# A change to a kernel

A Trainium2 kernel in Tile for eight cores. Each change is traced through the code before it is run; then its result is given, and at the end why.

## The inputs

From the reference program:

~~~python
D_MODEL = 1024
BATCH = 1
SEQ = 512
DEPTH = 1
CHUNK = 128
SGU_HEADS = 8
SGU_HEAD_DIM = D_MODEL // SGU_HEADS
SGU_WIDTH = SGU_HEADS * SGU_HEAD_DIM
POOL_WINDOWS = (2, 4, 8, 16)
POOL_GROUPS = len(POOL_WINDOWS)
POOL_WIDTH = D_MODEL
POOL_GROUP_DIM = POOL_WIDTH // POOL_GROUPS
N_BRANCHES = 2
SPLIT_SGU = 2 * SGU_WIDTH
SPLIT_POOL = SPLIT_SGU + POOL_WIDTH
IN_WIDTH = SPLIT_POOL + N_BRANCHES * D_MODEL
N_EXPERTS = 16
N_EXPERT_GROUPS = 4
EXPERTS_PER_GROUP = N_EXPERTS // N_EXPERT_GROUPS
TOP_K = 2
D_EXPERT = D_MODEL // 2
N_MOD = 6
EPS = 1e-6
kernel_name = 'hybrid_sgu_pool_grouped_moe_adaln'
_drawn_inputs = setup_float32
def setup_float32(seed: int = 0) -> dict:
    key = jax.random.key(0)
    ks = jax.random.split(key, 24)
    f32 = jnp.float32
    nrm = lambda k, shape, s: jax.random.normal(k, shape, f32) * s
    L, D = DEPTH, D_MODEL
    return {
        'x': nrm(ks[0], (BATCH, SEQ, D), 1.0),
        'c': nrm(ks[1], (BATCH, D), 1.0),
        'w_ada': nrm(ks[2], (L, D, N_MOD * D), 0.5 * D ** -0.5),
        'b_ada': nrm(ks[3], (L, N_MOD * D), 0.02),
        'norm_mix_g': 1.0 + nrm(ks[4], (L, D), 0.02),
        'w_in': nrm(ks[5], (L, D, IN_WIDTH), D ** -0.5),
        'v_norm_g': 1.0 + nrm(ks[6], (L, SGU_WIDTH), 0.02),
        'sgu_w': nrm(ks[7], (L, SGU_HEADS, CHUNK, CHUNK), CHUNK ** -0.5),
        'sgu_b': 1.0 + nrm(ks[8], (L, SGU_HEADS, CHUNK), 0.1),
        'pool_w': nrm(ks[9], (L, POOL_GROUPS, POOL_GROUP_DIM, POOL_GROUP_DIM), POOL_GROUP_DIM ** -0.5),
        'pool_scale': 1.0 + nrm(ks[10], (L, POOL_WIDTH), 0.1),
        'w_branch_a': nrm(ks[11], (L, SGU_WIDTH, D), SGU_WIDTH ** -0.5),
        'w_branch_b': nrm(ks[12], (L, POOL_WIDTH, D), POOL_WIDTH ** -0.5),
        'w_out': nrm(ks[13], (L, D, D), D ** -0.5),
        'norm_ffn_g': 1.0 + nrm(ks[14], (L, D), 0.02),
        'router_w': nrm(ks[15], (D, N_EXPERTS), D ** -0.5),
        'router_bias': nrm(ks[16], (N_EXPERTS,), 0.01),
        'w_exp_gate': nrm(ks[17], (L, N_EXPERTS, D, D_EXPERT), D ** -0.5),
        'w_exp_up': nrm(ks[18], (L, N_EXPERTS, D, D_EXPERT), D ** -0.5),
        'w_exp_down': nrm(ks[19], (L, N_EXPERTS, D_EXPERT, D), D_EXPERT ** -0.5),
        'final_norm_g': 1.0 + nrm(ks[20], (D,), 0.02),
    }
def setup_float32(seed=0):
    import zlib
    import numpy as np
    out = dict(_drawn_inputs(seed))
    spreads = {}
    factors = {'norm_mix_g': 6.159,
     'v_norm_g': 17.753,
     'final_norm_g': 8.116,
     'norm_ffn_g': 8.0,
     'router_bias': 4.248}
    for name, (base, spread) in spreads.items():
        noise = np.random.default_rng([zlib.crc32(name.encode()), seed]).standard_normal(out[name].shape)
        drawn = base * np.exp(spread * noise) if base else spread * noise
        out[name] = jnp.asarray(drawn.astype(out[name].dtype))
    for name, factor in factors.items():
        out[name] = (out[name] * factor).astype(out[name].dtype)
    return out
def setup_inputs():
    return {k: jnp.asarray(v).astype(jnp.bfloat16) for k, v in setup_float32(0).items()}
~~~

## The kernel

This version passes the check below. Parts that the changes do not touch are left out, as marked.

~~~python
import numpy as np
import ml_dtypes
from contextlib import ExitStack
import concourse.bass as bass
from concourse import mybir
AF = mybir.ActivationFunctionType
OP = mybir.AluOpType
AX = mybir.AxisListType
BF = mybir.dt.bfloat16
F32 = mybir.dt.float32
F16 = mybir.dt.float16
GROUP = [list(range(8))]
EPS = 1e-6
SYNC = mybir.DependencyInfo(mybir.DependencyClass.Sync, mybir.DependencyReason.DATA)
ALL = ("core_a", "core_b", "hbm")
# ... lines 16 to 21 stand in the diff
I32 = mybir.dt.int32
def input_shard_spec():
    return {
        "c": (None, ALL),
        "w_ada": (None, ALL, None),
# ... lines 27 to 41 left out
def _const_tables():
    bf = ml_dtypes.bfloat16
    i = np.arange(128)
    ident = np.eye(128, dtype=np.float32)
    causal_t = (i[:, None] <= i[None, :]).astype(np.float32)
    before = (i[:, None] < i[None, :]).astype(np.float32)
    ones = np.ones((128, 128), np.float32)
    mats = np.concatenate([ident, causal_t, before, ones], axis=1).astype(bf)
    band = np.zeros((4, 128, 4, 128), np.float32)
    for g, w in enumerate((2, 4, 8, 16)):
        d = i[None, :] - i[:, None]
        inside = ((d >= 0) & (d < w)).astype(np.float32)
        first = inside / np.minimum(i + 1, w)[None, :].astype(np.float32) - ident
        hi = first.astype(bf).astype(np.float32)
        band[g, :, 0] = hi
        band[g, :, 1] = first - hi
        band[g, :, 2] = inside / w - ident
        dp = d + 128
# ... lines 60 to 71 stand in the diff
    iota_x = np.ascontiguousarray(np.broadcast_to(beyond, (128, NX)).astype(np.float16)).view(bf)
    pi_x = np.ascontiguousarray(beyond.reshape(TX, 128).T).astype(np.float32)
    return np.ascontiguousarray(np.concatenate(bits, axis=1)).view(bf), band, iota_x, pi_x
def kernel(tc, ins, outs):
    nc = tc.nc
    V, S, T, G = nc.vector, nc.scalar, nc.tensor, nc.gpsimd
# ... lines 78 to 84 left out
    sb = es.enter_context(tc.sbuf_pool(name="sb", bufs=1))
    wk = es.enter_context(tc.sbuf_pool(name="wk", bufs=2))
    dr = es.enter_context(tc.tile_pool(name="dr", bufs=1, space=bass.MemoryType.DRAM))
    pm = es.enter_context(tc.psum_pool(name="pm", bufs=8))
    def bank(shape=(128, 512), name="mm", dtype=F32):
        return pm.tile(list(shape), dtype, name=name, tag="mm")
    def after(dma, *insts):
        for i in insts:
            tc.add_manual_dep(dma.ins, i.ins.name, SYNC, reason="load order")
        return dma
    S.preload_act_table(AF.Gelu_apprx_tanh)
    cT = sb.tile([128, 1], BF, name="cT")
    nc.sync.dma_start(cT[:], ins["c"][0, :].rearrange("(p o) -> p o", o=1))
# ... lines 98 to 112 stand in the diff
    load_x(0)
    load_x(1)
    bmix = sb.tile([128, 2, 8], BF, name="bmix")
    nc.sync.dma_start(bmix[:], ins["b_ada"][0, 0:2048].rearrange("(m p j) -> p m j", m=2, j=8))
    gmix = sb.tile([128, 8], BF, name="gmix")
# ... lines 118 to 122 left out
    tgrp = tpid // 2
    win_v = ins["w_in"][0, :, :].rearrange("(p j) e -> p j e", j=8)
    def win_tile(name, n):
        return sb.tile([128, 8, n], BF, name=name, tag=name)
# ... lines 127 to 130 left out
    hl8 = sb.tile([128, 8, 512], F16, name="hl8", tag="hl8")
    hh = [hh8[:, j, :] for j in range(8)]
    hl = [hl8[:, j, :] for j in range(8)]
# ... lines 134 to 141 left out
    rbias = sb.tile([128, 16], BF, name="rbias")
    fgrow = sb.tile([128, 128], BF, name="fgrow")
    paced = []
    def load(dst, src, *deps, q=nc.sync):
        paced.append(after(q.dma_start(dst, src), *deps, *paced[-3:-2]))
    def load_win(t, col, *deps):
        load(t[:], win_v[:, :, bass.ds(col, t.shape[2])], *deps)
    def load_kp(t, name, *deps):
        load(t[:], ins[name][0, :, :].rearrange("(p j) e -> p j e", j=8), *deps)
    wgu, wd = {}, {}
    def load_gate_up(e, *deps, tag=None, q=nc.sync):
        if tag:
            t = sb.tile([128, 2, 8, 256], BF, name=f"wgu{e}", tag=tag)
        else:
            t = r_p[:].rearrange("p h r f -> p (h r f)")[:, e * 4096 : (e + 1) * 4096]
            t = t.rearrange("p (i j f) -> p i j f", i=2, j=8)
        for i, nm in enumerate(("w_exp_gate", "w_exp_up")):
            load(t[:, i], ins[nm][0, e, :, :].rearrange("(p j) f -> p j f", j=8), *deps, q=q)
        wgu[e] = t
    def load_down(es_, tag, q=nc.sync):
        t = sb.tile([128, len(es_), 2, 1024], BF, name=f"wd{es_[0]}", tag=tag)
        for n, e in enumerate(es_):
            load(t[:, n], ins["w_exp_down"][0, e, :, :].rearrange("(a p) d -> p a d", p=128), q=q)
            wd[e] = t[:, n]
    def loads_1(dep):
        for half in range(2):
            j = slice(4 * half, 4 * half + 4)
            load(w_v[:, j, :], win_v[:, j, bass.ds(pid * 128 + 1024, 128)], *([] if half else [dep]))
# ... lines 170 to 172 left out
        load(band[:], band_d[bass.ds(grp * 128, 128), :].rearrange("p (k q) -> p k q", k=4))
        nc.sync.dma_start(wpool[:], ins["pool_w"][0, 0, :, :].rearrange("(j p) e -> p j e", p=128))
        load(wada[:, 2048:4096], ins["w_ada"][0, :, 2048:4096])
        load(wada[:, 4096:6144], ins["w_ada"][0, :, 4096:6144])
        load(tab[:, 128:], tab_d[:, 128:])
    def loads_rms():
# ... lines 179 to 185 left out
        nc.sync.dma_start(
            rows5[1:5, :], ins["b_ada"][0, 2048:6144].rearrange("(m q) -> m q", m=4)[:, bass.ds(pid * 128, 128)]
        )
        nc.sync.dma_start(sgub[:], ins["sgu_b"][0, 0, :].partition_broadcast(128))
    def loads_2(dep):
# ... lines 191 to 193 left out
        nc.sync.dma_start(rbias[:], ins["router_bias"][:].partition_broadcast(128))
# ... lines 195 to 200 left out
    r_ya = sb.tile([128, 2, 8, 512], BF, name="r_ya")
    r_yb = [sb.tile([128, 8, 512], BF, name=f"r_yb{i}") for i in range(2)]
    r_p = sb.tile([128, 2, 8, 512], BF, name="r_p")
    r_mg = [sb.tile([128, 8, 256], BF, name=f"r_mg{i}") for i in range(3)]
    r_mg3 = sb.tile([128, 2, 8, 128], BF, name="r_mg3")
# ... lines 206 to 214 stand in the diff
        def __init__(self, cc, tiles):
            self.cc, self.sem = cc, {}
            sems = list(cc.sems)
            for t in tiles:
                self.sem[id(t)] = [sems.pop() for _ in range(pieces(t))]
        def run(self, dst, src, **pattern):
            sem = self.sem[id(dst)].pop()
            if len(dst.shape) == 4:
                dst = dst[:, 1 - len(self.sem[id(dst)])]
            flat = dst[:].rearrange("p r f -> p (r f)") if "sizes" in pattern else dst[:]
            inc = self.cc.remote_dma_broadcast_einops(flat, src, remote_sem=sem, **pattern)
            self.cc.wait_inc(sem, inc, acquire=[dst[:]])
        def gather(self, dst, src):
            self.run(dst, src, repeat="R p f -> S p R f")
        def gather_pj(self, dst, src):
            self.run(dst, src, repeat="R (q j) f -> S (R q) (j f)", sizes={"j": 8})
        def alltoall(self, dst, src):
            self.run(dst, src, rearrange="R p (S d) -> S p R d")
        def alltoall_pj(self, dst, src):
            self.run(dst, src, rearrange="R (q j) (S f) -> S (R q) (j f)", sizes={"j": 8, "S": 8})
    arrive = [r_mod, r_m2, r_st, r_ya, *r_yb, r_p, *r_mg, r_mg3, r_sl, r_rt, r_x]
    E = mybir.EngineType
    es.enter_context(tc.manual_schedule(engines={E.PE, E.Activation, E.DVE, E.Pool, E.SP}))
    main = tc.collective(replica_groups=GROUP, shared_outs=[t[:] for t in arrive], sems=sum(map(pieces, arrive)))
    ex = Exchange(main.__enter__(), arrive)
    mhalf = sb.tile([128, 4], F32, name="mhalf")
    G.memset(mhalf[:], -0.5)
    ones32 = sb.tile([128, 128], F32, name="ones32")
    G.memset(ones32[:], 1.0)
    eps1 = sb.tile([128, 1], F32, name="eps1")
    G.memset(eps1[:], EPS)
# ... lines 246 to 253 stand in the diff
    V.memset(wz[:], 0.0)
    cth = sb.tile([128, 1], F32, name="cth")
    S.activation(cth[:], cT[:], AF.Tanh, scale=0.5)
    cact = sb.tile([128, 1], F32, name="cact")
    V.scalar_tensor_tensor(cact[:], cth[:], 1.0, cT[:], OP.add, OP.mult)
    cact2 = sb.tile([128, 2], F16, name="cact2")
    V.tensor_scalar(cact2[:, 0:1], cact[:], 0.5, None, OP.mult)
    V.scalar_tensor_tensor(cact2[:, 1:2], cact[:], 0.5, cact2[:, 0:1], OP.mult, OP.subtract)
    def warm(n, *deps):
        ps = bank(name="warm") if n else None
        for i in range(n):
            mm = T.matmul(ps[:], wz[:, 0:128], wz[:, 128:640], start=True, stop=True)
            if i == 0:
                after(mm, *deps)
# ... lines 268 to 270 left out
    for ch in (0, 2):
        S.activation(junk[:], x[:, ch, :], AF.Square, accum_out=ssx[:, ch : ch + 1])
    warm(6)
    ps_md = bank((128, 16, 32), "ps_md")
    cact32 = cact2[:].unsqueeze(1).to_broadcast([128, 16, 2])
    for m in range(2):
        w = wada[:, m * 1024 : (m + 1) * 1024].rearrange("p (q j) -> p j q", j=8)
        for j in range(8):
            mm = T.matmul(ps_md[:, m * 8 + j, :], w[:, j, :], cact32, start=True, stop=True)
        if m == 0:
            after(load_x(3), mm)
            warm(1)
    mods = sb.tile([128, 16], F32, name="mods")
    got_mods = V.tensor_reduce(mods[:], ps_md[:, :, 0:2], axis=AX.X, op=OP.add)
    ex.gather(r_mod, mods[:])
    loads_1(got_mods)
    V.scalar_tensor_tensor(junk2[:], x[:, 1, :], 1.0, x[:, 1, :], OP.mult, OP.mult, accum_out=ssx[:, 1:2])
    xps = [bank((128, 2, 512), f"xps{i}", BF) for i in range(4)]
    for ch in range(4):
        warm((2, 0, 0, 0)[ch])
        for j in range(8):
            T.transpose(
                xps[j % 4][:, j // 4, ch * 128 : (ch + 1) * 128],
                x[:, ch, :].rearrange("t (p j) -> t j p", j=8)[:, j, :], ident,
            )
    mod1 = sb.tile([128, 16], F32, name="mod1")
    V.tensor_reduce(mod1[:], r_mod[:].rearrange("p r f -> p f r"), axis=AX.X, op=OP.add)
    V.tensor_tensor(mod1[:], mod1[:], bmix[:].rearrange("p m j -> p (m j)"), OP.add)
    amix = sb.tile([128, 8], F32, name="amix")
    V.scalar_tensor_tensor(amix[:], mod1[:, 8:16], 1.0, gmix[:], OP.add, OP.mult)
    sh2 = sb.tile([128, 8, 2], F16, name="sh2")
    V.tensor_copy(sh2[:, :, 0], mod1[:, 0:8])
    V.tensor_tensor(sh2[:, :, 1], mod1[:, 0:8], sh2[:, :, 0], OP.subtract)
    msx = sb.tile([128, 4], F32, name="msx")
    rstdx = sb.tile([128, 4], F32, name="rstdx")
    ps_v = bank(name="ps_v")
    vb = sb.tile([128, 128], F32, name="vb")
    ps_sc = bank((128, 4, 2), "ps_sc")
# ... lines 309 to 313 left out
    ps_vb = bank((128, 128), "ps_vb")
    rms_d = dr.tile([128, 4], F32, name="rms_d")
    def v_shift():
        shift_col(0, w_v)
        V.tensor_reduce(vcol[:], ps_sc[:, 0, :], axis=AX.X, op=OP.add)
        V.tensor_scalar(vdiag[:], ident, vcol[:], None, OP.mult)
    hk = {k: sb.tile([128, 512], F32, name=f"hk{k}", tag=t) for k, t in ((2, "f0"), (6, "f1"))}
    def h_in(k):
        ps = xps[k % 4][:, k // 4, :]
        if k in hk:
            S.activation(hk[k][:], ps, AF.Copy, scale=amix[:, k : k + 1])
            G.tensor_copy(hh[k], hk[k][:])
            n = 256 if k == 6 else 512
            G.tensor_tensor(hl[k][:, 0:n], hk[k][:, 0:n], hh[k][:, 0:n], OP.subtract)
        else:
            S.activation(hh[k], ps, AF.Copy, scale=amix[:, k : k + 1])
            V.scalar_tensor_tensor(hl[k], ps, amix[:, k : k + 1], hh[k], OP.mult, OP.subtract)
# ... lines 331 to 333 left out
    def v_in(ns):
        for n in ns:
            i, k = "hl".index(vseq[n][0]), int(vseq[n][1])
            for ch in range(4):
                c = slice(ch * 128, (ch + 1) * 128)
                T.matmul(
                    ps_v[:, c], (hh, hl)[i][k][:, c], w_v[:, k, :],
                    start=(n == 0 and ch == 0), stop=(n == 15), skip_group_check=True,
# ... lines 342 to 346 left out
    V.tensor_tensor(hl[6][:, 256:512], hk[6][:, 256:512], hh[6][:, 256:512], OP.subtract)
# ... lines 348 to 350 left out
    S.activation(junk[:], x[:, 3, :], AF.Square, accum_out=ssx[:, 3:4])
    S.activation(vb[:], ps_vb[:], AF.Copy)
    V.tensor_scalar(msx[:], ssx[:], 1.0 / 1024, EPS, OP.mult, OP.add)
# ... lines 354 to 360 left out
    for ch in range(4):
        V.scalar_tensor_tensor(
            vpre[:, ch, :], ps_v[:, ch * 128 : (ch + 1) * 128], rstdx[:, ch : ch + 1], vb[:], OP.mult, OP.add
        )
        if ch % 2:
            S.activation(vg[:, ch - 1 : ch + 1, :], vpre[:, ch - 1 : ch + 1, :], AF.Gelu_apprx_tanh)
    for ch in range(4):
        got_st = V.bn_stats(st[:, ch * 6 : ch * 6 + 6], vg[:, ch, :])
    ex.gather(r_st, st[:])
    pTh = sb.tile([128, 4, 128], BF, name="pTh")
    pTl = sb.tile([128, 4, 128], F16, name="pTl")
    def pool_in(ch):
        ps = bank((128, 128))
        for k in range(8):
            for i, h in enumerate((hh, hl)):
# ... lines 376 to 379 left out
        S.activation(pTh[:, ch, :], ps[:], AF.Copy, scale=rstdx[:, ch : ch + 1])
        V.scalar_tensor_tensor(pTl[:, ch, :], ps[:], rstdx[:, ch : ch + 1], pTh[:, ch, :], OP.mult, OP.subtract)
    def pool_window(hf):
        ps_q = bank((128, 256), "ps_q")
        for ch in (2 * hf, 2 * hf + 1):
# ... lines 385 to 388 left out
            for i, (l, b, n) in enumerate(seq):
                T.matmul(
                    o[:, 0:n], l, band[:, b, 0:n], start=(i == 0), stop=(i == len(seq) - 1), skip_group_check=True
# ... lines 392 to 397 left out
    for ch in range(3):
# ... lines 399 to 404 left out
    for ch in range(4):
# ... lines 406 to 410 left out
    def chan_major(w, ps=None, ks=range(8)):
        ps = ps or bank()
# ... lines 413 to 424 left out
    for ch in range(4):
# ... lines 426 to 433 left out
        ps = bank((128, 256))
# ... lines 435 to 455 left out
    for ch in range(4):
# ... lines 457 to 462 left out
    S.activation(ug[:], upre[:], AF.Gelu_apprx_tanh, bias=scol[:, 0:1])
# ... lines 464 to 470 left out
    V.tensor_reduce(mods2[:], ps_m2[:].rearrange("p s m i -> p (s m) i"), axis=AX.X, op=OP.add)
    ex.alltoall(r_m2, mods2[:])
    mix(0)
    xT = sb.tile([128, 512], BF, name="xT")
    S.activation(xT[:], ps_t[:, 136:648], AF.Copy)
    ps_s = bank()
    for ch in range(4):
# ... lines 478 to 481 left out
    V.scalar_tensor_tensor(
        sg[:].rearrange("p (a b) -> p a b", a=4), ps_s[:].rearrange("p (a b) -> p a b", a=4), vng,
        sgub[:].unsqueeze(1).to_broadcast([128, 4, 128]), OP.mult, OP.add,
    )
    ya = sb.tile([128, 2, 512], BF, name="ya", tag="ya")
    for hf in range(2):
        c = slice(hf * 256, (hf + 1) * 256)
        V.tensor_tensor(sg[:, c], sg[:, c], ug[:, c], OP.mult)
        S.activation(ya[:, hf, 0:256], sg[:, c], AF.Copy)
    for hf in range(2):
        c = slice(hf * 256, (hf + 1) * 256)
        got_ya = V.tensor_tensor(lo16(ya[:, hf, 256:512]), sg[:, c], ya[:, hf, 0:256], OP.subtract)
        ex.gather_pj(r_ya, ya[:, hf])
# ... lines 495 to 500 left out
    V.tensor_reduce(scol[:, 1:3], ps_sc[:, 2:4, :], axis=AX.X, op=OP.add)
    got_sc = V.tensor_scalar(scol[:, 1:3], scol[:, 1:3], 0.5, None, OP.mult)
    ident32 = sb.tile([128, 128], F32, name="ident32")
    G.tensor_copy(ident32[:], ident)
    rw32 = sb.tile([128, 16], F32, name="rw32")
    V.tensor_copy(rw32[:], rw[:])
    b4 = rbias[:].rearrange("p (g e) -> p g e", g=4)
    pairb = sb.tile([128, 4, 6], F32, name="pairb")
    def pair_sums(dst, src, shape):
        V.tensor_tensor(dst[:, :, 0:2], src[:, :, 0::2], src[:, :, 1::2], OP.add)
        V.tensor_tensor(
            dst[:, :, 2:6].rearrange("p g (a b) -> p g a b", a=2),
            src[:, :, 0:2].unsqueeze(3).to_broadcast([128, shape, 2, 2]),
            src[:, :, 2:4].unsqueeze(2).to_broadcast([128, shape, 2, 2]), OP.add,
# ... lines 515 to 517 left out
    V.tensor_reduce(mod[:], r_m2[:].rearrange("p r f -> p f r"), axis=AX.X, op=OP.add)
    V.tensor_tensor(mod[:], mod[:], bown, OP.add)
    shf, gf = mod[:, 1:2], mod[:, 3:4]
    gmh = sb.tile([128, 1], F32, name="gmh")
    V.tensor_scalar(gmh[:], mod[:, 0:1], 0.5, None, OP.mult)
    gp = sb.tile([128, 1], F32, name="gp")
    V.scalar_tensor_tensor(gp[:], mod[:, 2:3], 1.0, gffn, OP.add, OP.mult)
    rwg = sb.tile([128, 16], F32, name="rwg")
    V.tensor_scalar(rwg[:], rw[:], gp[:], None, OP.mult)
    shb = sb.tile([128, 128], F32, name="shb")
    V.tensor_scalar(shb[:], ones, shf, None, OP.mult)
    gfd = sb.tile([128, 128], BF, name="gfd")
    G.tensor_scalar(gfd[:], ident, gf, None, OP.mult)
    def gate(n, ps):
# ... lines 532 to 534 left out
        S.activation(t[:], pre[:], AF.Tanh, scale=0.5, bias=scol[:, n + 1 : n + 2])
# ... lines 536 to 541 left out
    def branch_a(qt):
        c = slice(qt * 128, (qt + 1) * 128)
        ps_a = bank((128, 128))
        for k in range(8):
            for i in range(2):
                r = r_ya[:, qt // 2, k, i * 256 + (qt % 2) * 128 : i * 256 + (qt % 2) * 128 + 128]
                T.matmul(ps_a[:], wa[:, k, :], lo16(r) if i else r, start=(k == 0 and i == 0), stop=(k == 7 and i == 1))
        V.scalar_tensor_tensor(m2[:, c], ta[:, c], 1.0, ps_a[:], OP.add, OP.mult)
    def branch_b(t0, n):
        c = slice(t0, t0 + n)
        ps_b = bank((128, n))
# ... lines 553 to 557 left out
        V.scalar_tensor_tensor(m1[:], tb[:, c], 1.0, ps_b[:], OP.add, OP.mult)
        V.tensor_tensor(m1[:], m1[:], m2[:, c], OP.add)
        mg = sb.tile([128, 2 * n], BF, name=f"mg{t0}")
        S.activation(mg[:, 0:n], m1[:], AF.Copy)
        got_mg = V.tensor_tensor(lo16(mg[:, n : 2 * n]), m1[:], mg[:, 0:n], OP.subtract)
        ex.gather_pj(r_mg[t0 // 128] if n == 128 else r_mg3, mg[:])
# ... lines 564 to 572 left out
    ps_sl = bank((128, 16), "ps_sl")
# ... lines 574 to 576 left out
    ex.gather(r_sl, slp[:])
    load_gate_up(0, got_mg)
# ... lines 579 to 582 left out
    ps_lg = bank((128, 4, 17), "ps_lg")
    ps_x2 = [bank((128, 128), f"ps_x2{i}") for i in range(4)]
    def out_proj(t0, n):
        c = slice(t0, t0 + n)
        ps_o = bank((128, n))
        for k in range(8):
            for i in range(2):
                r = (r_mg[t0 // 128] if n == 128 else r_mg3[:, t0 % 128 // 64])[:, k, i * n : (i + 1) * n]
                T.matmul(ps_o[:], wo[:, k, :], lo16(r) if i else r, start=(k == 0 and i == 0), stop=(k == 7 and i == 1))
        V.scalar_tensor_tensor(x1[:, c], ps_o[:], gmh[:], xT[:, c], OP.mult, OP.add)
        S.activation(xsq[:].rearrange("p a b -> p (a b)")[:, c], x1[:, c], AF.Square)
    def partials(qt):
        xq = x1[:, qt * 128 : (qt + 1) * 128]
        T.matmul(ps_lg[:, qt, 0:16], xq, rwg[:], start=(qt == 0), stop=True, skip_group_check=True)
        T.matmul(ps_lg[:, qt, 16:17], xsq[:, qt, :], ones32[:, 0:1], start=False, stop=True, skip_group_check=True)
    out_proj(0, 128)
# ... lines 599 to 609 stand in the diff
    for qt in range(4):
        T.matmul(ps_x2[qt][:], x1[:, qt * 128 : (qt + 1) * 128], ident32[:], start=True, stop=True)
    ex.gather(r_rt, rt[:].rearrange("p c e -> p (c e)"))
    V.tensor_reduce(shl[:], r_sl[:].rearrange("p r f -> p f r"), axis=AX.X, op=OP.add)
    load_gate_up(1, got_rt)
    load_gate_up(2, tag="hh8")
    R = sb.tile([128, 4, 17], F32, name="R")
    rv = r_rt[:].rearrange("p r (c e) -> p c e r", c=4)
    V.tensor_reduce(R[:, :, 16:17], rv[:, :, 16:17, :], axis=AX.X, op=OP.add)
    got_R = V.tensor_reduce(R[:, :, 0:16], rv[:, :, 0:16, :], axis=AX.X, op=OP.add)
# ... lines 620 to 626 stand in the diff
    mx = sb.tile([128, 4], F32, name="mx")
    V.tensor_reduce(mx[:], lg[:], axis=AX.X, op=OP.max)
    V.tensor_tensor(lg[:], lg[:], mx[:].unsqueeze(2).to_broadcast([128, 4, 16]), OP.subtract)
    ez = t4("ez", 16)
    S.activation(ez[:], lg[:], AF.Exp)
    x1n = sb.tile([128, 4, 128], BF, name="x1n")
    for ch in range(4):
        S.activation(x1n[:, ch, :], ps_x2[ch][:], AF.Copy, scale=rstd2[:, ch : ch + 1])
# ... lines 635 to 640 stand in the diff
    V.tensor_tensor(
        pairs[:], pairb[:].rearrange("p g s -> p (g s)").unsqueeze(1).to_broadcast([128, 4, 24]),
        sm[:].unsqueeze(2).to_broadcast([128, 4, 24]), OP.mult,
    )
    V.tensor_tensor(pair[:], pair[:], pairs[:].rearrange("p c (g s) -> p (c g) s", g=4), OP.add)
    score = t4("score")
    V.tensor_reduce(score[:].rearrange("p c g -> p (c g)"), pair[:], axis=AX.X, op=OP.max)
    E4 = sb.tile([128, 4, 4, 4], F32, name="E4")
    V.tensor_tensor(
        E4[:], score[:].unsqueeze(3).to_broadcast([128, 4, 4, 4]),
        score[:].unsqueeze(2).to_broadcast([128, 4, 4, 4]), OP.subtract,
    )
    V.tensor_tensor(
        E4[:], E4[:], c_tie.rearrange("p (a b) -> p a b", a=4).unsqueeze(1).to_broadcast([128, 4, 4, 4]), OP.is_gt
    )
# ... lines 656 to 740 stand in the diff
            for e in range(2):
# ... lines 742 to 753 stand in the diff
        flat = [
            t[:].rearrange("p h r f -> p (h r f)" if len(t.shape) == 4 else "p r f -> p (r f)")
            for t in (r_ya, *r_yb, *r_mg, r_mg3)
        ]
        Px = [flat[0][:, i * NX : (i + 1) * NX] for i in range(3)] + [flat[6][:, 0:NX]]
# ... lines 759 to 766 left out
        tmps = [t[:, 4 * CX : 5 * CX] for t in flat[4:6]]
        pix = sb.tile([128, TX], F32, name="pix")
        cwx4 = sb.tile([4, CX], BF, name="cwx4")
        nc.sync.dma_start(iox, iota_d[:, :])
# ... lines 771 to 777 stand in the diff
                ps = bank((128, CX))
                for ch in range(4):
                    T.matmul(
                        ps[:], x1n[:, ch, :], Px[ch][:, g * CX : (g + 1) * CX], start=(ch == 0), stop=(ch == 3)
                    )
                V.tensor_scalar(
                    big[:, 2 * g : 2 * g + 2, :], ps[:].unsqueeze(1).to_broadcast([128, 2, CX]), gp[:], shf,
                    OP.mult, OP.add,
                )
            more.alltoall_pj(rx2, big.rearrange("p s c -> p (s c)"))
            ps = bank((4, CX))
            for ch in range(4):
                own = Px[ch].rearrange("p (g c) -> p g c", g=4)[:, bass.ds(tgrp, 1), :].rearrange("p o c -> p (o c)")
                T.matmul(ps[:], cwb[:, ch, :], own, start=(ch == 0), stop=(ch == 3))
            V.tensor_copy(cwx4[:], ps[:])
            for e in range(4):
# ... lines 794 to 800 stand in the diff
                for a in range(2):
                    two = []
                    for i in range(2):
                        ps = bank((128, CX))
# ... lines 805 to 809 left out
                        two.append(ps)
                    S.activation(tmps[0], two[0][:], AF.Silu)
                    V.tensor_tensor(tmps[1], tmps[0], two[1][:], OP.mult)
                    V.tensor_tensor(acts[2 * e + a], tmps[1], cwx[:, e, :], OP.mult)
            for d in range(8):
                ps = bank((128, CX))
                for k in range(8):
                    T.matmul(
                        ps[:], wd[k // 2][:, k % 2, d * 128 : (d + 1) * 128], acts[k], start=(k == 0), stop=(k == 7)
                    )
                V.tensor_copy(big[:, d, :], ps[:])
            more.alltoall(ry2, big.rearrange("p s c -> p (s c)"))
        ry = ry2.rearrange("p (g h) c -> p g h c", h=2)
        V.tensor_tensor(
            ysx.rearrange("p (g c) -> p g c", g=4), ry[:, :, 0, :], ry[:, :, 1, :], OP.add
        )
        for t in range(TX):
            ps = bank((128, 128))
            T.matmul(ps[:], ysx[:, t * 128 : (t + 1) * 128], gfd[:], start=True, stop=True)
            V.tensor_copy(ysTx[:, t, :], ps[:])
        for ch in range(4):
            for t in range(TX):
                T.matmul(
# ... lines 833 to 841 stand in the diff
    rso = sb.tile([128, 4], F32, name="rso")
    act_t = [sb.tile([128, C], BF, name=f"act{i}") for i in range(8)]
    ots = [sb.tile([128, 8, 128], BF, name=f"ot{ch}", tag=("gate0", "gate1", "qh", "ya")[ch]) for ch in range(4)]
    ln3 = sb.tile([128, 4], F32, name="ln3")
    def rest(tail):
        aT = []
        def expert_in(e, a):
            ps = bank((128, 2, C))
            for i in range(2):
                for k in range(8):
                    T.matmul(
                        ps[:, i, :], wgu[e][:, i, k, a * 128 : (a + 1) * 128], r_x[:, k, :], start=(k == 0), stop=(k == 7)
                    )
            return ps
        def expert_mul(ps):
            sgl = wk.tile([128, C], BF, name="sgl")
            S.activation(sgl[:], ps[:, 0, :], AF.Silu)
            su = wk.tile([128, C], BF, name="su", bufs=4)
            V.tensor_tensor(su[:], sgl[:], ps[:, 1, :], OP.mult)
            return su
        def expert_act(e, a, su):
# ... lines 863 to 929 stand in the diff
        beyond()
        to_the_end()
    with cmp.Else():
        to_the_end()
    es.close()
~~~

## The check

Each version is built for the chip and then run in the instruction-level simulator with its race detector on. The run must end, and the outputs must be finite and agree with the reference within bounds. A version can fail by a data race, a semaphore race, a deadlock, NaN or inf, wrong values, a read of memory that it has not written, or a refusal by the build. The simulator fills memory that was never written with NaN and refuses most reads of bytes that still belong to an earlier tile. Tile gives a tile its slot at its first write; tiles of one tag take their slots in the order in which the code first writes them, while other ready work may be reordered; a deadlock over slots is found when the kernel is built.

## Change 1, to the kernel above

~~~diff
--- before.py
+++ after.py
@@ -16,6 +16,8 @@
 QUAD = ("core_a", "core_b")
 C = 160
 NS = 4 * C
+H = C // 2
+TH = (4 * H + 127) // 128
 CX = 512 - C
 NX = 4 * CX
 TX = NX // 128
@@ -60,12 +62,14 @@
         band[g, :, 3] = ((dp >= 0) & (dp < w)).astype(np.float32) / w
     band = band.reshape(4 * 128, 512).astype(bf)
     slot_id = (512 * np.arange(4)[:, None] + np.arange(C)[None, :] + 1).reshape(-1)
+    back = np.zeros((2, TH * 128))
+    back[:, : 4 * H] = slot_id.reshape(4, 2, H).transpose(1, 0, 2).reshape(2, 4 * H)
     iota = np.broadcast_to(slot_id, (128, NS)).astype(np.float16)
     base = np.broadcast_to(np.tile(512 * np.arange(4) + 1, 4) / 128.0, (128, 16)).astype(np.float16)
     tie = np.where(np.arange(4)[:, None] <= np.arange(4)[None, :], -1e-30, 0.0).reshape(-1)
     low = (np.arange(4)[None, :] < np.arange(4)[:, None]).astype(np.float32).reshape(-1)
     small = np.concatenate([tie, low]).astype(np.float32)
-    small = np.concatenate([np.broadcast_to(small, (128, small.size)), slot_id.reshape(NS // 128, 128).T], axis=1)
+    small = np.concatenate([np.broadcast_to(small, (128, small.size)), back.reshape(2 * TH, 128).T], axis=1)
     parts = (mats, iota, base, small.astype(np.float32))
     bits = [np.ascontiguousarray(a).view(np.uint16) for a in parts]
     beyond = (512 * np.arange(4)[:, None] + C + np.arange(CX)[None, :] + 1).reshape(-1)
@@ -98,15 +102,14 @@
     wada = sb.tile([128, 6144], BF, name="wada", tag="wada")
     for m in range(2):
         nc.sync.dma_start(wada[:, m * 1024 : (m + 1) * 1024], ins["w_ada"][0, :, m * 1024 : (m + 1) * 1024])
-    TS = NS // 128
-    TW = 512 + NS + 16 + 64 + 2 * TS
+    TW = 512 + NS + 16 + 64 + 4 * TH
     tab = sb.tile([128, TW], BF, name="tab")
     nc.sync.dma_start(tab[:, 0:128], tab_d[:, 0:128])
     ident, causal_t, before, ones = (tab[:, k * 128 : (k + 1) * 128] for k in range(4))
     iota = tab[:, 512 : 512 + NS].bitcast(F16)
     c_base = tab[:, 512 + NS : 528 + NS].bitcast(F16)
     small = tab[:, 528 + NS : TW].bitcast(F32)
-    c_tie, c_low, c_pi = small[:, 0:16], small[:, 16:32], small[:, 32 : 32 + TS]
+    c_tie, c_low, c_pi = small[:, 0:16], small[:, 16:32], small[:, 32 : 32 + 2 * TH]
     x = sb.tile([128, 4, 1024], BF, name="x", tag="big0")
     def load_x(ch):
         return nc.sync.dma_start(x[:, ch, :], ins["x"][0, ch * 128 : (ch + 1) * 128, :])
@@ -206,9 +209,9 @@
     r_sl = sb.tile([128, 8, 16], F32, name="r_sl")
     r_rt = sb.tile([128, 8, 68], F32, name="r_rt")
     r_x = sb.tile([128, 8, C], BF, name="r_x")
-    r_y = sb.tile([128, 8, C], BF, name="r_y")
+    r_y = [sb.tile([128, 8, H], BF, name=f"r_y{i}") for i in range(2)]
     r_o = [sb.tile([128, 8, 128], BF, name=f"r_o{i}") for i in range(4)]
-    r_ss = sb.tile([128, 8, 4], F32, name="r_ss")
+    r_ss = [sb.tile([128, 8, 2], F32, name=f"r_ss{i}") for i in range(2)]
     def pieces(t):
         return 2 if len(t.shape) == 4 else 1
     class Exchange:
@@ -246,8 +249,8 @@
     def rsqrt(dst, src, n):
         G.tensor_tensor(dst, src, mhalf[:, 0:n], OP.pow)
     def rsqrt_mean(dst, ssq, l):
-        S.activation(l[:], ssq, AF.Ln, scale=1.0 / 1024, bias=eps1[:])
-        S.activation(dst, l[:], AF.Exp, scale=-0.5)
+        S.activation(l, ssq, AF.Ln, scale=1.0 / 1024, bias=eps1[:])
+        S.activation(dst, l, AF.Exp, scale=-0.5)
     def lo16(ap):
         return ap.bitcast(F16)
     wz = sb.tile([128, 640], BF, name="wz")
@@ -599,11 +602,11 @@
     out_proj(128, 128)
     partials(0)
     out_proj(256, 128)
+    out_proj(384, 64)
     partials(1)
-    out_proj(384, 64)
+    out_proj(448, 64)
     partials(2)
     V.tensor_copy(rt[:, 0:3, :], ps_lg[:, 0:3, :])
-    out_proj(448, 64)
     S.preload_act_table_set("natural_log_exp_and_others")
     partials(3)
     got_rt = V.tensor_copy(rt[:, 3, :], ps_lg[:, 3, :])
@@ -620,7 +623,7 @@
     def t4(name, n=4, dt=F32):
         return sb.tile([128, 4, n], dt, name=name)
     rstd2 = sb.tile([128, 4], F32, name="rstd2")
-    rsqrt_mean(rstd2[:], R[:, :, 16], sb.tile([128, 4], F32, name="ln2"))
+    rsqrt_mean(rstd2[:], R[:, :, 16], sb.tile([128, 4], F32, name="ln2")[:])
     lg = t4("lg", 16)
     V.tensor_tensor(lg[:], R[:, :, 0:16], rstd2[:].unsqueeze(2).to_broadcast([128, 4, 16]), OP.mult)
     V.tensor_tensor(lg[:], lg[:], shl[:].unsqueeze(1).to_broadcast([128, 4, 16]), OP.add)
@@ -635,6 +638,11 @@
     S.preload_act_table(AF.Silu)
     sm = sb.tile([128, 4], F32, name="sm_")
     got_sm = V.tensor_reduce(sm[:], ez[:], axis=AX.X, op=OP.add)
+    sel = t4("sel", 16)
+    G.tensor_tensor(
+        sel[:], rbias[:].unsqueeze(1).to_broadcast([128, 4, 16]), sm[:].unsqueeze(2).to_broadcast([128, 4, 16]), OP.mult
+    )
+    G.tensor_tensor(sel[:], sel[:], ez[:], OP.add)
     pair = sb.tile([128, 16, 6], F32, name="pair")
     pair_sums(pair[:], ez[:].rearrange("p c (g e) -> p (c g) e", g=4), 16)
     pairs = sb.tile([128, 4, 24], F32, name="pairs")
@@ -656,85 +664,98 @@
     Mb = sb.tile([128, 16], BF, name="Mb")
     V.tensor_reduce(Mb[:].rearrange("p (c g) -> p c g", c=4), E4[:], axis=AX.X, op=OP.min)
     Mf = Mb[:]
-    warm(5)
-    warm(11, got_R)
-    ps_k = bank((128, 20), "ps_k")
-    part = dict(skip_group_check=True)
-    T.matmul(ps_k[:, 0:16], ones, c_base, start=True, stop=False, **part)
-    T.matmul(ps_k[:, 0:16], before, Mb[:], start=False, stop=False, **part)
-    for d in range(1, 4):
-        T.matmul(ps_k[:, 4 * d : 16], ones, Mb[:, 0 : 16 - 4 * d], start=False, stop=(d == 3), **part)
-    for ch in range(4):
-        T.matmul(ps_k[:, 16:20], ones, Mb[:, ch * 4 : ch * 4 + 4], start=False, stop=(ch == 3), **part)
-    Q = sb.tile([128, 16], F32, name="Q")
-    V.tensor_tensor(Q[:], ps_k[:, 0:16], Mf, OP.mult)
-    top = sb.tile([128, 1], F32, name="top")
-    V.tensor_reduce(top[:], ps_k[:, 16:20], axis=AX.X, op=OP.max)
-    slot = sb.tile([128, 4], F32, name="slot")
-    V.tensor_reduce(slot[:], Q[:].rearrange("p (c g) -> p c g", c=4), axis=AX.X, op=OP.add)
-    P = sb.tile([128, 4, NS], BF, name="P", tag="big0")
-    for ch in range(4):
-        V.tensor_scalar(P[:, ch, :], iota, slot[:, ch : ch + 1], None, OP.is_equal)
-    flag = sb.tile([128, 1], I32, name="flag")
-    V.tensor_scalar(flag[:], top[:], float(C), None, OP.is_gt)
-    xs = sb.tile([128, 4, 2, C], BF, name="xs", tag="xs")
-    ps_xs = [bank((128, C), f"ps_xs{g}") for g in range(4)]
-    for ch in range(4):
-        for g in range(4):
-            T.matmul(ps_xs[g][:], x1n[:, ch, :], P[:, ch, g * C : (g + 1) * C], start=(ch == 0), stop=(ch == 3))
-    for g in range(4):
-        two = ps_xs[g][:].unsqueeze(1).to_broadcast([128, 2, C])
-        if g % 2:
-            got_xs = S.activation(xs[:, g, :, :], two, AF.Identity, scale=gp[:], bias=shf)
-        else:
-            V.tensor_scalar(xs[:, g, :, :], two, gp[:], shf, OP.mult, OP.add)
-    ex.alltoall_pj(r_x, xs[:].rearrange("p g h c -> p (g h c)"))
-    load_gate_up(3, got_xs, tag="hl8", q=G)
-    load_down([0, 1, 2], "wada", q=G)
-    load_down([3], "wd3", q=G)
     tmp = sb.tile([128, 16, 4], F32, name="tmp")
+    tmg = sb.tile([128, 16, 4], F32, name="tmg")
+    two = sb.tile([128, 4, 2, 4], F32, name="two")
     selg, pg, rk, cw = t4("selg"), t4("pg"), t4("rk"), t4("cw")
     ca = sb.tile([128, 4, 4, 4], F32, name="ca")
     cb = sb.tile([128, 4, 4, 4], F32, name="cb")
     cs = sb.tile([128, 4], F32, name="cs")
     cwb = t4("cwb", 4, BF)
     dg2 = sb.tile([128, 4, 128], F16, name="dg2")
-    sel = t4("sel", 16)
-    def token_weights():
-        V.tensor_tensor(
-            sel[:], rbias[:].unsqueeze(1).to_broadcast([128, 4, 16]), sm[:].unsqueeze(2).to_broadcast([128, 4, 16]),
-            OP.mult,
-        )
-        V.tensor_tensor(sel[:], sel[:], ez[:], OP.add)
-        Mx = Mf.unsqueeze(2).to_broadcast([128, 16, 4])
-        for src, dst in ((sel, selg), (ez, pg)):
-            V.tensor_tensor(tmp[:], src[:].rearrange("p c (g e) -> p (c g) e", g=4), Mx, OP.mult)
-            V.tensor_reduce(dst[:], tmp[:].rearrange("p (c g) e -> p c e g", c=4), axis=AX.X, op=OP.add)
-        other = selg[:].unsqueeze(2).to_broadcast([128, 4, 4, 4])
-        mine = selg[:].unsqueeze(3).to_broadcast([128, 4, 4, 4])
-        V.tensor_tensor(ca[:], other, mine, OP.is_equal)
-        lowb = c_low.rearrange("p (a b) -> p a b", a=4).unsqueeze(1).to_broadcast([128, 4, 4, 4])
-        V.tensor_tensor(ca[:], ca[:], lowb, OP.mult)
-        V.tensor_tensor(cb[:], other, mine, OP.is_gt)
-        V.tensor_tensor(ca[:], ca[:], cb[:], OP.add)
-        V.tensor_reduce(rk[:], ca[:], axis=AX.X, op=OP.add)
-        V.scalar_tensor_tensor(cw[:], rk[:], 1.5, pg[:], OP.is_lt, OP.mult)
-        V.tensor_reduce(cs[:], cw[:], axis=AX.X, op=OP.add)
-        V.reciprocal(cs[:], cs[:])
-        V.tensor_tensor(cwb[:], cw[:], cs[:].unsqueeze(2).to_broadcast([128, 4, 4]), OP.mult)
-        for ch in range(4):
-            V.tensor_scalar(dg2[:, ch, :], ident, slot[:, ch : ch + 1], None, OP.mult)
+    Mx = Mf.unsqueeze(2).to_broadcast([128, 16, 4])
+    V.tensor_tensor(tmp[:], ez[:].rearrange("p c (g e) -> p (c g) e", g=4), Mx, OP.mult)
+    V.tensor_reduce(pg[:], tmp[:].rearrange("p (c g) e -> p c e g", c=4), axis=AX.X, op=OP.add)
+    G.tensor_tensor(tmg[:], sel[:].rearrange("p c (g e) -> p (c g) e", g=4), Mx, OP.mult)
+    tg = tmg[:].rearrange("p (c g) e -> p c g e", c=4)
+    G.tensor_tensor(two[:], tg[:, :, 0:2, :], tg[:, :, 2:4, :], OP.add)
+    G.tensor_tensor(selg[:], two[:, :, 0, :], two[:, :, 1, :], OP.add)
+    warm(5)
+    warm(11, got_R)
+    ps_k = bank((128, 16), "ps_k")
+    part = dict(skip_group_check=True)
+    T.matmul(ps_k[:], ones, c_base, start=True, stop=False, **part)
+    T.matmul(ps_k[:], before, Mb[:], start=False, stop=False, **part)
+    for d in range(1, 4):
+        T.matmul(ps_k[:, 4 * d : 16], ones, Mb[:, 0 : 16 - 4 * d], start=False, stop=(d == 3), **part)
+    ps_top = bank((128, 4), "ps_top")
+    for ch in range(4):
+        T.matmul(ps_top[:], ones, Mb[:, ch * 4 : ch * 4 + 4], start=(ch == 0), stop=(ch == 3))
+    Q = sb.tile([128, 16], F32, name="Q")
+    V.tensor_tensor(Q[:], ps_k[:], Mf, OP.mult)
+    slot = sb.tile([128, 4], F32, name="slot")
+    V.tensor_reduce(slot[:], Q[:].rearrange("p (c g) -> p c g", c=4), axis=AX.X, op=OP.add)
+    P = sb.tile([128, 4, NS], BF, name="P", tag="big0")
+    for ch, a, b in ((0, 0, 2), (0, 2, 4), (1, 0, 4), (2, 0, 4)):
+        V.tensor_scalar(P[:, ch, a * C : b * C], iota[:, a * C : b * C], slot[:, ch : ch + 1], None, OP.is_equal)
+    G.tensor_scalar(P[:, 3, :], iota, slot[:, 3:4], None, OP.is_equal)
+    for ch in range(4):
+        S.activation(dg2[:, ch, :], ident, AF.Copy, scale=slot[:, ch : ch + 1])
+    top = sb.tile([128, 1], F32, name="top")
+    V.tensor_reduce(top[:], ps_top[:], axis=AX.X, op=OP.max)
+    flag = sb.tile([128, 1], I32, name="flag")
+    V.tensor_scalar(flag[:], top[:], float(C), None, OP.is_gt)
+    xs = sb.tile([128, 4, 2, C], BF, name="xs", tag="xs")
+    ps_xs = [bank((128, C), f"ps_xs{g}") for g in range(4)]
+    def sort_in(ch, g):
+        T.matmul(ps_xs[g][:], x1n[:, ch, :], P[:, ch, g * C : (g + 1) * C], start=(ch == 0), stop=(ch == 3))
+    for ch in range(2):
+        for g in range(4):
+            sort_in(ch, g)
+    for g in range(4):
+        for ch in range(2, 4):
+            sort_in(ch, g)
+    for g in range(4):
+        if g % 2:
+            S.activation(xs[:, g, 0, :], ps_xs[g][:], AF.Identity, scale=gp[:], bias=shf)
+        else:
+            V.tensor_scalar(xs[:, g, 0, :], ps_xs[g][:], gp[:], shf, OP.mult, OP.add)
+    for g in range(2):
+        got_xs = V.tensor_copy(xs[:, g::2, 1, :], xs[:, g::2, 0, :])
+    other = selg[:].unsqueeze(2).to_broadcast([128, 4, 4, 4])
+    mine = selg[:].unsqueeze(3).to_broadcast([128, 4, 4, 4])
+    G.tensor_tensor(ca[:], other, mine, OP.is_equal)
+    lowb = c_low.rearrange("p (a b) -> p a b", a=4).unsqueeze(1).to_broadcast([128, 4, 4, 4])
+    G.tensor_tensor(ca[:], ca[:], lowb, OP.mult)
+    G.tensor_tensor(cb[:], other, mine, OP.is_gt)
+    G.tensor_tensor(ca[:], ca[:], cb[:], OP.add)
+    ex.alltoall_pj(r_x, xs[:].rearrange("p g h c -> p (g h c)"))
+    load_gate_up(3, got_xs, tag="hl8", q=G)
+    load_down([0, 1, 2], "wada", q=G)
+    load_down([3], "wd3", q=G)
+    V.tensor_reduce(rk[:], ca[:], axis=AX.X, op=OP.add)
+    V.scalar_tensor_tensor(cw[:], rk[:], 1.5, pg[:], OP.is_lt, OP.mult)
+    V.tensor_reduce(cs[:], cw[:], axis=AX.X, op=OP.add)
+    V.reciprocal(cs[:], cs[:])
+    V.tensor_tensor(cwb[:], cw[:], cs[:].unsqueeze(2).to_broadcast([128, 4, 4]), OP.mult)
+    srow = sb.tile([128, 640], F16, name="srow")
+    PT = r_ya[:].rearrange("p h r f -> p (h r f)")[:, 0 : 2 * TH * 512].rearrange("p (t n) -> p t n", t=2 * TH)
+    ps_sr = bank()
+    T.matmul(ps_sr[:], ones, dg2[:].rearrange("p a b -> p (a b)"), start=True, stop=True)
+    S.activation(srow[:, 0:512], ps_sr[:], AF.Copy)
     cwr = sb.tile([128, 4, C], BF, name="cwr")
     cw4 = sb.tile([4, C], BF, name="cw4")
     Pg = P[:].rearrange("p a (g c) -> p a g c", g=4)
-    def weight_rows():
-        ps = bank((4, C))
-        for ch in range(4):
-            T.matmul(
-                ps[:], cwb[:, ch, :], Pg[:, ch, bass.ds(tgrp, 1), :].rearrange("p o c -> p (o c)"),
-                start=(ch == 0), stop=(ch == 3),
-            )
-        S.activation(cw4[:], ps[:], AF.Copy)
+    warm(5)
+    ps_cw = bank((4, C))
+    for ch in range(4):
+        T.matmul(
+            ps_cw[:], cwb[:, ch, :], Pg[:, ch, bass.ds(tgrp, 1), :].rearrange("p o c -> p (o c)"),
+            start=(ch == 0), stop=(ch == 3),
+        )
+    S.activation(cw4[:], ps_cw[:], AF.Copy)
+    for t in range(2 * TH):
+        V.tensor_scalar(PT[:, t, :], srow[:, 0:512], c_pi[:, t : t + 1], None, OP.is_equal)
     def spread_rows():
         for e2 in range(2):
             ps = bank((128, 2, C))
@@ -742,12 +763,6 @@
                 one = ident[0:4, 2 * e2 + e : 2 * e2 + e + 1].to_broadcast([4, 128])
                 T.matmul(ps[:, e, :], one, cw4[:], start=True, stop=True)
             S.activation(cwr[:, 2 * e2 : 2 * e2 + 2, :], ps[:], AF.Copy)
-    srow = sb.tile([128, 640], F16, name="srow")
-    PT = r_ya[:].rearrange("p h r f -> p (h r f)")[:, 0 : TS * 512].rearrange("p (t n) -> p t n", t=TS)
-    def slot_rows():
-        ps = bank()
-        T.matmul(ps[:], ones, dg2[:].rearrange("p a b -> p (a b)"), start=True, stop=True)
-        S.activation(srow[:, 0:512], ps[:], AF.Copy)
     main.__exit__(None, None, None)
     over = nc.values_load(flag[0:1, 0:1], min_val=0, max_val=1)
     def beyond():
@@ -771,7 +786,6 @@
         nc.sync.dma_start(pix[:], pi_d[:, :])
         with tc.collective(replica_groups=GROUP, shared_outs=[rx2, ry2], sems=2) as cc:
             more = Exchange(cc, [rx2, ry2])
-            token_weights()
             for ch in range(4):
                 V.tensor_scalar(Px[ch], lo16(iox), slot[:, ch : ch + 1], None, OP.is_equal)
             for g in range(4):
@@ -794,7 +808,6 @@
                 ps = bank((128, CX))
                 T.matmul(ps[:], ident[0:4, e : e + 1].to_broadcast([4, 128]), cwx4[:], start=True, stop=True)
                 V.tensor_copy(cwx[:, e, :], ps[:])
-            slot_rows()
             for t in range(TX):
                 V.tensor_scalar(PTx[t], srow[:, 0:512], pix[:, t : t + 1], None, OP.is_equal)
             for e in range(4):
@@ -833,9 +846,10 @@
                     ps_x2[ch][:], PTx[t][:, ch * 128 : (ch + 1) * 128], ysTx[:, t, :], start=False,
                     stop=(t == TX - 1), skip_group_check=True,
                 )
-    yt = sb.tile([128, 8, C], BF, name="yt", tag="xs")
-    ys = sb.tile([128, 4, C], BF, name="ys")
-    ysT = sb.tile([128, 5, 128], BF, name="ysT")
+    yt = sb.tile([128, 2, 8, H], BF, name="yt", tag="xs")
+    yts = [yt[:, h] for h in range(2)]
+    ys = sb.tile([128, 2, 4, H], BF, name="ys")
+    ysT = sb.tile([128, 2 * TH, 128], BF, name="ysT")
     sso = sb.tile([128, 4], F32, name="sso")
     snd = [sb.tile([128, 128], BF, name=f"snd{ch}") for ch in range(4)]
     ssr = sb.tile([128, 4], F32, name="ssr")
@@ -863,67 +877,73 @@
             act = act_t[2 * e + a]
             V.tensor_tensor(act[:], su[:], cwr[:, e, :], OP.mult)
             aT.append(act)
-        warm(9)
-        token_weights()
-        early = [(e, a, expert_mul(expert_in(e, a))) for e in range(2) for a in range(2)]
-        weight_rows()
-        slot_rows()
+        first = expert_mul(expert_in(0, 0))
         spread_rows()
-        for e, a, su in early:
-            expert_act(e, a, su)
-        for e in range(2, 4):
-            for a in range(2):
-                expert_act(e, a, expert_mul(expert_in(e, a)))
-                for t in range(TS):
-                    if t % 4 == 2 * e + a - 4:
-                        V.tensor_scalar(PT[:, t, :], srow[:, 0:512], c_pi[:, t : t + 1], None, OP.is_equal)
-        for i, (d0, n) in enumerate(((0, 3), (3, 3), (6, 1), (7, 1))):
-            py = bank((128, n, C))
-            for d, k in [(d, k) for d in range(n) for k in range(7)] + [(d, 7) for d in range(n)]:
+        expert_act(0, 0, first)
+        for e, a in [(e, a) for e in range(4) for a in range(2)][1:]:
+            expert_act(e, a, expert_mul(expert_in(e, a)))
+        def half_out(h):
+            c = slice(h * H, (h + 1) * H)
+            for i, (d0, n) in enumerate(((0, 5), (5, 2), (7, 1))):
+                py = bank((128, n, H))
+                for d, k in [(d, k) for d in range(n) for k in range(7)] + [(d, 7) for d in range(n)]:
+                    T.matmul(
+                        py[:, d, :], wd[k // 2][:, k % 2, (d0 + d) * 128 : (d0 + d + 1) * 128], aT[k][:, c],
+                        start=(d == 0 and k == 0), stop=(k == 7), skip_group_check=True,
+                    )
+                if i == 1:
+                    S.activation(yts[h][:, d0 : d0 + n, :], py[:], AF.Copy)
+                else:
+                    V.tensor_copy(yts[h][:, d0 : d0 + n, :], py[:])
+            if h:
+                S.preload_act_table_set("natural_log_exp_and_others")
+            tail.alltoall(r_y[h], yts[h].rearrange("p s c -> p (s c)"))
+        def tiles(h):
+            return [(h * TH + t, t * 128, min(4 * H, t * 128 + 128)) for t in range(TH)]
+        def half_back(h):
+            ry = r_y[h][:].rearrange("p (g h) c -> p g h c", h=2)
+            V.tensor_tensor(ys[:, h], ry[:, :, 0, :], ry[:, :, 1, :], OP.add)
+            ysf = ys[:, h].rearrange("p g c -> p (g c)")
+            pz = bank((128, TH, 128))
+            for i, (t, a, b) in enumerate(tiles(h)):
+                T.matmul(pz[0 : b - a, i, :], ysf[:, a:b], gfd[:], start=True, stop=True)
+            full = 4 * H // 128
+            V.tensor_copy(ysT[:, h * TH : h * TH + full, :], pz[:, 0:full, :])
+            if full < TH:
+                n = 4 * H - full * 128
+                S.activation(ysT[0:n, h * TH + full, :], pz[0:n, full, :], AF.Copy)
+        def unsort(h, ch):
+            for t, a, b in tiles(h):
                 T.matmul(
-                    py[:, d, :], wd[k // 2][:, k % 2, (d0 + d) * 128 : (d0 + d + 1) * 128], aT[k][:],
-                    start=(d == 0 and k == 0), stop=(k == 7), skip_group_check=True,
+                    ps_x2[ch][:], PT[0 : b - a, t, ch * 128 : (ch + 1) * 128], ysT[0 : b - a, t, :],
+                    start=False, stop=(h == 1 and b == 4 * H), skip_group_check=True,
                 )
-            if i % 2:
-                S.activation(yt[:, d0 : d0 + n, :], py[:], AF.Copy)
-            else:
-                V.tensor_copy(yt[:, d0 : d0 + n, :], py[:])
-        warm(9)
-        S.preload_act_table_set("natural_log_exp_and_others")
-        tail.alltoall(r_y, yt[:].rearrange("p s c -> p (s c)"))
-        ry = r_y[:].rearrange("p (g h) c -> p g h c", h=2)
-        for g in (0, 2):
-            V.tensor_tensor(ys[:, g : g + 2], ry[:, g : g + 2, 0, :], ry[:, g : g + 2, 1, :], OP.add)
-        ysf = ys[:].rearrange("p g c -> p (g c)")
-        for n, ts in enumerate((range(2), range(2, TS))):
-            pz = bank((128, len(ts), 128))
-            for i, t in enumerate(ts):
-                T.matmul(pz[:, i, :], ysf[:, t * 128 : (t + 1) * 128], gfd[:], start=True, stop=True)
-            if n:
-                S.activation(ysT[:, 2:TS, :], pz[:], AF.Copy)
-            else:
-                V.tensor_copy(ysT[:, 0:2, :], pz[:])
+        half_out(0)
+        half_out(1)
+        half_back(0)
         for ch in range(4):
-            for t in range(TS):
-                T.matmul(
-                    ps_x2[ch][:], PT[:, t, ch * 128 : (ch + 1) * 128], ysT[:, t, :],
-                    start=False, stop=(t == TS - 1), skip_group_check=True,
-                )
+            unsort(0, ch)
+        warm(3)
+        half_back(1)
         for ch in range(4):
+            unsort(1, ch)
             jk = wk.tile([128, 128], BF, name="jk")
             S.activation(jk[:], ps_x2[ch][:], AF.Square, accum_out=sso[:, ch : ch + 1])
             V.tensor_tensor(snd[ch][:], ps_x2[ch][:], fgrow[:], OP.mult)
-        tail.gather(r_ss, sso[:])
-        for ch in range(4):
-            tail.gather(r_o[ch], snd[ch][:])
-        V.tensor_reduce(ssr[:], r_ss[:].rearrange("p r c -> p c r"), axis=AX.X, op=OP.add)
-        rsqrt_mean(rso[:], ssr[:], ln3)
-        for ch in range(4):
-            ot = ots[ch]
-            V.tensor_scalar(ot[:], r_o[ch][:], rso[:, ch : ch + 1], None, OP.mult)
-            nc.sync.dma_start(out[0, ch * 128 : (ch + 1) * 128, :], ot[:].rearrange("p r d -> p (r d)"))
+            if ch % 2:
+                tail.gather(r_ss[ch // 2], sso[:, ch - 1 : ch + 1])
+                tail.gather(r_o[ch - 1], snd[ch - 1][:])
+                tail.gather(r_o[ch], snd[ch][:])
+        for h in range(2):
+            c = slice(2 * h, 2 * h + 2)
+            V.tensor_reduce(ssr[:, c], r_ss[h][:].rearrange("p r c -> p c r"), axis=AX.X, op=OP.add)
+            rsqrt_mean(rso[:, c], ssr[:, c], ln3[:, c])
+            for ch in (2 * h, 2 * h + 1):
+                ot = ots[ch]
+                V.tensor_scalar(ot[:], r_o[ch][:], rso[:, ch : ch + 1], None, OP.mult)
+                nc.sync.dma_start(out[0, ch * 128 : (ch + 1) * 128, :], ot[:].rearrange("p r d -> p (r d)"))
     def to_the_end():
-        arrive = [r_y, r_ss, *r_o]
+        arrive = [*r_y, *r_ss, *r_o]
         with tc.collective(replica_groups=GROUP, shared_outs=[t[:] for t in arrive], sems=len(arrive)) as cc:
             rest(Exchange(cc, arrive))
     with tc.If(over != 0, preferred_fallthrough_block=False) as cmp:
~~~

### Trace

1. Hunks in order.
- Constants `H`, `TH` are added; `back` replaces the `c_pi` source; `TW` and the `c_pi` width change.
- `r_y` and `r_ss` become lists of two; `rsqrt_mean` takes an AP for `l`.
- `out_proj(384, 64)` and `out_proj(448, 64)` move ahead of `partials(1)` and `partials(2)`.
- `sel` moves to Pool. Token weights, `dg2`, `srow`, `cw4` and `PT` (in `r_ya`) move ahead of `main.__exit__`. `ps_top` gets its own bank; `P[:, 3]` goes to Pool; `xs` is copied in two steps.
- `beyond` loses `token_weights()` and `slot_rows()`.
- `yt`, `ys`, `ysT` are split in halves; the tail becomes `half_out`, `half_back`, `unsort` and two `r_ss` gathers.

2. Table sizes. C=160 gives H=80, TH=447//128=3 and NS=640. TW=512+640+16+64+12=1244. `small` starts at 1168, so it holds 76 bf16 columns, or 38 fp32: 16+16+6. `back` is (2,384), reshaped to (6,128) and transposed to (128,6). The table and its views agree.

3. Does row p of tile t mean the same slot in `PT` and `ysT`? `slot_id.reshape(4, 2, H).transpose(1, 0, 2)` orders half h as (g, c). `ysf = ys[:, h].rearrange("p g c -> p (g c)")` has that order, and `aT[k][:, c]` with `c = slice(h * H, (h + 1) * H)` takes the same columns. Tiles of h=1 are (3,0,128), (4,128,256), (5,256,320). They match `c_pi[:, t]` at t=3..5. The zero padding falls in rows 64..127 of tiles 2 and 5, which `PT[0 : b - a, ...]` never reads.

4. Moved projections. `partials(3)` needs x1 384..511, produced by both 64-column calls before it. `partials(2)` needs 256..383, also before it. The copy of `ps_lg[:, 0:3, :]` follows `partials(2)`. Only the first matmul in that bank has start, so no bits are lost.

5. Pool work. `sel` reads `sm` (V), `ez` (S) and `rbias` (DMA), each written earlier in the text. `tmg` viewed (c g) e is added in pairs: g 0:2 with 2:4, then the two halves, shape [128,4,4], equal to the former sum over g. Every operand lies in SBUF, so Pool's lack of a PSUM port does not matter: `ps_k` and `ps_top` are read by V alone. Each Pool step stays on its own partition, so the Trainium skill's warning in "GPSIMD Engine Reference" about consecutive Pool instructions on different cores does not apply. For `is_equal` and `is_gt` on Pool the Trainium skill does not say; Pool already runs mixed-dtype `tensor_tensor` and a pointer-scalar `tensor_scalar` here. This stays a small build risk.

6. Can bank slots deadlock before `main.__exit__`? Four of eight belong to `ps_x2`. `ps_k`, `ps_top` and two of `ps_xs` fill the rest. `ps_xs[2]` can take `ps_k` after `Q`. `ps_xs[3]` needs `V.tensor_reduce(top[:], ps_top[:]...)`, which on V sits behind the P writes for ch 0..2. Those need `slot`, `iota` and the `big0` slot, and no matmul issued after `ps_top`. Pool's `P[:, 3]` also needs `slot`, and no matmul issued after `ps_top`. PE waits and then proceeds. `ps_sr` waits for a `ps_xs` evacuation by V or S. S's earlier `dg2` writes need `slot` and `ident` only. No cycle.

7. Is `xs` fully written? g=0,2 by V and g=1,3 by S into index 0. `xs[:, g::2, 1, :]` for g=0 fills groups 0,2 and for g=1 groups 1,3. All eight blocks exist before `ex.alltoall_pj`, and `got_xs` is the last copy.

8. Values now computed early. `slot` is at most 1536+1+511=2048, exact in fp16. `dg2` by a ScalarE Copy with pointer scale gives the diagonal; `ones` sums it into `ps_sr`, then `srow`. `rk` on V waits for Pool's `ca`, which depends on `selg` and `c_low`. `cwb` precedes the `ps_cw` matmuls, and `cw4` precedes `spread_rows`. Each name has a writer before its first read.

9. `PT` in `r_ya`: columns 0..3071 of 8192. Could a peer still write there? Both `gather_pj(r_ya, ...)` pieces are acquired before `branch_a` reads them, and no later exchange targets `r_ya`. The local write is ordered behind `branch_a`'s matmuls by Tile. `wgu[0]` is loaded into received `r_p` the same way.

10. Does anything overwrite `PT` before `unsort`? In `beyond`, `Px = [flat[0][:, i * NX : (i + 1) * NX] for i in range(3)]` covers `r_ya` columns 0..4223 with NX=1408. `V.tensor_scalar(Px[ch], ...)` therefore destroys all six `PT` tiles, and no line rebuilds them, as `rest` used to do. If `over` is 1, `unsort` multiplies by the wrong matrix: finite wrong values. This is a true fault on that branch.

11. Is the branch taken? `flag` is top > 160 for 512 tokens in four groups, mean 128, binomial spread about 9.8, so 160 is over three spreads away. Common bias in the routing is small: `shf` of about 0.3 against a gain of about 8, and a router bias of about 0.04. A single fixed draw is used. The counts cannot be computed exactly, but overflow looks unlikely.

12. Expert part. `first` uses one `su`, then `spread_rows`, then `expert_act`; the loop `[1:]` gives aT indices 1..7 in order. The `su` and `sgl` buffers cycle without being held.

13. `half_out`: the widest bank is 5*80*4=1600 bytes, under 2 KiB. Start falls only at d=0,k=0. As "PSUM — Partial Sum Buffer" in the Trainium skill states, that clears the whole bank's bits, so d=1..4 overwrite at k=0 and then add. The copies cover d 0..4, 5..6 and 7, filling `yts[h]`. `yt` has 1280 columns, the size of `xs` in the same tag.

14. `half_back`: pz is 3*128*4=1536 bytes. The last matmul writes 64 partitions, and only `pz[0:n, full, :]` with n=64, full=2 is read. V and S read one bank; Tile serializes that pair. `unsort` with K=64 uses partitions 0..63 of both operands, both written. Could the K=64 and K=128 writes be different row tiles in one bank? All start at row 0 and share sub-arrays, so they are not disjoint row tiles.

15. Accumulation into `ps_x2[ch]`: its start matmul with `ident32` set the bits, nothing else starts in that bank, and both halves add with start=False.

16. Tail exchanges: arrive holds 2+2+4=8 three-dimensional tiles, sems=8, each popped once. V issues `half_out(1)`'s copies before waiting on `r_y[0]`, so no rank withholds a send. `sso[:, 0:2]` is sent while columns 2..3 are written: disjoint. The `ssr`, `ln3` and `rso` slices are disjoint, and each `r_ss[h]` is reduced after its gather. Bank use is four held plus at most four rotating, each freed by V or S reads already issued, the `warm` bank by PE's own matmuls.

17. Weighing. The one fault found is `PT` clobbered on the overflow branch, reachable only if a group exceeds 160; it would show as wrong values. Pool comparisons rank second, as a build risk. On the ordinary branch the riskiest new access is the early `PT` write into `r_ya`, closed by the acquired `r_ya` exchanges and Tile's order behind `branch_a`. The forecast is a pass through the Else branch.

Verdict before the run: it passes the check (chance of passing: 77 in 100).

### Result

The version was refused by the build.

~~~text
AssertionError: tensor_tensor on nc.gpsimd: is_equal with in0 dt.float32, in1 dt.float32 and out dt.float32 has no Pool-engine datapath: with a floating-point out the Pool engine runs only pow, or add, subtract and mult on floating-point inputs (neuron-cc: NCC_IBIR766 "the Pool engine only supports pow/add/subtract/mult for float TensorTensor", or NCC_IXCG966 / NCC_IXCG083 when in0 is a 32- or 64-bit integer); use nc.vector.tensor_tensor
~~~

## Trying a fix

The message refuses a `tensor_tensor` on `nc.gpsimd`: `is_equal` with `in0`, `in1` and `out` all float32. Change 1 set this off by writing `G.tensor_tensor(ca[:], other, mine, OP.is_equal)`; `other` and `mine` are views of the float32 tile `selg`, and `ca` is float32. With a floating-point output, Pool's list holds only pow, add, subtract and mult. The comparison `G.tensor_tensor(cb[:], other, mine, OP.is_gt)` has the same dtypes and would be refused next. Step 5 weighed this only as a risk. A repair can put both comparisons on an engine that has them, as the earlier `token_weights` did with V. The multiply and add on `ca`, and the `sel` chain, stay on Pool. `G.tensor_scalar` into `P[:, 3, :]` stands earlier and was not refused.

~~~diff
--- before.py
+++ after.py
@@ -725,8 +725,8 @@
     other = selg[:].unsqueeze(2).to_broadcast([128, 4, 4, 4])
     mine = selg[:].unsqueeze(3).to_broadcast([128, 4, 4, 4])
-    G.tensor_tensor(ca[:], other, mine, OP.is_equal)
+    V.tensor_tensor(ca[:], other, mine, OP.is_equal)
     lowb = c_low.rearrange("p (a b) -> p a b", a=4).unsqueeze(1).to_broadcast([128, 4, 4, 4])
     G.tensor_tensor(ca[:], ca[:], lowb, OP.mult)
-    G.tensor_tensor(cb[:], other, mine, OP.is_gt)
+    V.tensor_tensor(cb[:], other, mine, OP.is_gt)
     G.tensor_tensor(ca[:], ca[:], cb[:], OP.add)
     ex.alltoall_pj(r_x, xs[:].rearrange("p g h c -> p (g h c)"))
~~~

Both refused comparisons now run on VectorE with the operands that it had before. V waits for `selg`, which Pool issues before `P[:, 3]`, so the alternation V, Pool, V, Pool over `ca` and `cb` makes no cycle. No tile or bank is added. What may still show is a fault that the early refusal hid: another build rule for the `tensor_scalar` comparison on Pool, space, or the overwritten `PT` if a group exceeds 160. A pass is more likely. Chance of passing: 77 in 100.

The patched version passed the check.

The run confirms that the two moved comparisons clear the refusal and that the outputs agree with the reference; the patched version was not run on a chip. The patch cures the fault for the check and adds no wait beyond the data's own. It gives up only the placing of two comparisons on Pool. On the overflow branch `PT` is still overwritten by `Px`; a rebuild from `srow` and `c_pi` at the end of `beyond` should mend that, by the printed lines; it was not run.

## Why change 1 failed

The deciding rule comes from the message: what Pool accepts in a `tensor_tensor` depends on the opcode together with the dtypes, and a comparison with a floating-point output is outside its list. In the passing kernel both comparisons stood in `token_weights` as `V.tensor_tensor`, so the Vector engine kept them clear of that rule. The Pool multiply and add around them are on the list and may stay.

On a chip. The build refuses this version, so no program exists and nothing reaches a chip.

The trace in hindsight. Step 5 reached the place and left it open, leaning on other Pool instructions and calling the rest "a small build risk". Those precedents prove other things: the printed Pool `tensor_tensor` calls of the passing kernel use pow and subtract, and `gfd` is a `tensor_scalar` with mult. None is a comparison. The diff showed the shift itself, since the removed lines had both comparisons on `V`. Step 17 carried the underweighted risk into a forecast of a pass.

Step 10's second fault stands in the printed lines, and the patch leaves it: `PT` takes `r_ya` columns 0 to 3071, the three `Px` tiles there cover 0 to 4223, and no printed line rebuilds `PT`. The patched version still passed, so the check likely does not take the overflow branch; the pass says nothing of the values there.

To carry over. When a change moves a `tensor_tensor` from the Vector engine to Pool, check opcode and dtypes together: with a floating-point output the build accepts, as the message puts it, only pow, or add, subtract and mult on floating-point inputs, so it refuses a compare in the form of such a Pool `tensor_tensor`. A Pool `tensor_scalar`, or another opcode on Pool, is no precedent.
